# Adaptive-norm hybrid layers: bidirectional retention, gated convolution and feed-forward networks

A Trainium2 kernel in Tile, and a series of changes to it. Each change is traced through the code, then its result is given.

The kernel runs a retention layer and a gated-convolution layer, each followed by a feed-forward network, over 1024 tokens; most matmul operands are split into high and low float32r parts and multiplied with three matmuls. TensorE accumulates in eight PSUM banks (tag "p"), VectorE, ScalarE and GpSimd form splits, norms and Strassen-style combinations, and intermediate results go through DRAM tiles such as `k_d` and `u_d`. SBUF is shared by tag: 38 slots "u", 13 "t", 6 "e" in the first phase and then 12 "l". Side work (operands, scores, modulation columns, output rows) waits in the deque `hooks`, and `unit_done` emits the next one or more of them between products. The place where a hook is emitted fixes its order in the code, from which Tile derives the dependencies and the slot order.

## The inputs

The reference program's inputs, by name, type and shape:

~~~text
x: float32 [1, 1024, 1024]
c: float32 [1, 1024]
ctx: float32 [1, 256, 1024]
c_ctx: float32 [1024]
ada_w: float32 [2, 1024, 6144]
ada_b: float32 [2, 6144]
norm_mix: float32 [2, 1024]
norm_ffn: float32 [2, 1024]
ret_w_qkvg: float32 [1, 1024, 6144]
ret_w_o: float32 [1, 2048, 1024]
conv_w_in: float32 [1, 1024, 3072]
conv_w: float32 [1, 3, 1024]
conv_w_out: float32 [1, 1024, 1024]
ffn_w1: float32 [2, 1024, 2816]
ffn_w3: float32 [2, 1024, 2816]
ffn_w2: float32 [2, 2816, 1024]
final_norm: float32 [1024]
~~~

## The kernel

This version passes the check below.

~~~python
from collections import deque
from contextlib import ExitStack
import numpy as np
import concourse.bass as bass
import concourse.tile as tile
from concourse import mybir
from concourse._compat import with_exitstack
from concourse.masks import make_identity
F32 = mybir.dt.float32
F32R = mybir.dt.float32r
I32 = mybir.dt.int32
AF = mybir.ActivationFunctionType
ALU = mybir.AluOpType
P = 128
D = 1024
T = 1024
CTX = 256
TB = 512
NTB = T // TB
KT = D // P
HEADS = 4
DK = 256
DV = 512
NCH = T // P
NCX = CTX // P
FH = 2816
FT = FH // P
EPS = 1e-6
R_O = ((0, 6), (6, 6), (12, 4))
R_F = ((0, 6), (6, 6), (12, 6), (18, 4))
R_C = ((0, 4), (4, 4))
C_ADAB = 0
C_NMIX = 96
C_NFFN = 112
C_FIN = 128
C_CONV = 136
N_COLS = 160
N_UNITS = 38
N_EXTRA = 6
N_TILES = 13
@with_exitstack
def hybrid_kernel(ctx: ExitStack, tc: tile.TileContext, a: dict):
    nc = tc.nc
    const = ctx.enter_context(tc.tile_pool(name="const", bufs=1))
    up = ctx.enter_context(tc.tile_pool(name="up", bufs=N_UNITS))
    tp = ctx.enter_context(tc.tile_pool(name="tp", bufs=N_TILES))
    sm = ctx.enter_context(tc.tile_pool(name="sm", bufs=4))
    dr = ctx.enter_context(tc.tile_pool(name="dr", bufs=1, space=bass.MemoryType.DRAM))
    pp = ctx.enter_context(
        tc.tile_pool(name="pp", bufs=8, space=bass.MemoryType.PSUM, reuse_waits="tile")
    )
    def unit():
        return up.tile([P, 2, 512], F32R, tag="u", name="u")
    def raw():
        return up.tile([P, 1024], F32, tag="u", name="raw")
    def ttile():
        return tp.tile([P, 512], F32, tag="t", name="tt")
    first_phase = ExitStack()
    extra = {"e": first_phase.enter_context(tc.tile_pool(name="ep", bufs=N_EXTRA))}
    def raw2():
        return extra["e"].tile([P, 1024], F32, tag="e", name="raw2")
    def next_phase():
        first_phase.close()
        extra["l"] = ctx.enter_context(tc.tile_pool(name="lp", bufs=2 * N_EXTRA))
    def ttile2():
        return extra["l"].tile([P, 512], F32, tag="l", name="t2")
    def bank():
        return pp.tile([P, 512], F32, tag="p", name="ps")
    cols = const.tile([P, N_COLS], F32, name="cols")
    nc.sync.dma_start(cols, a["cols"])
    cc = const.tile([P, KT, 2], F32, name="cc")
    nc.sync.dma_start(cc, a["cc"])
    sc = const.tile([P, KT, 2], F32, name="sc")
    nc.scalar.activation(sc, cc, AF.Silu)
    ident = const.tile([P, P], F32, name="ident")
    make_identity(nc, ident)
    ones = const.tile([P, P], F32, name="ones")
    nc.vector.memset(ones, 1.0)
    hooks = deque()
    def unit_done(n=1):
        for _ in range(n):
            if hooks:
                hooks.popleft()()
    def flush():
        while hooks:
            hooks.popleft()()
    def nothing():
        pass
    def split(dst_hi, dst_lo, src, eng=None):
        nc.scalar.copy(dst_hi, src)
        (eng or nc.vector).tensor_sub(dst_lo, src, dst_hi.bitcast(F32))
    def mm3(ps, w_hi, w_lo, x_hi, x_lo, first, last, group=True):
        kw = {} if group else {"skip_group_check": True}
        nc.tensor.matmul(ps, w_hi, x_lo, start=first, stop=False, **kw)
        nc.tensor.matmul(ps, w_lo, x_hi, start=False, stop=False, **kw)
        nc.tensor.matmul(ps, w_hi, x_hi, start=False, stop=last, **kw)
    def rsqrt(dst, v, n):
        s = sm.tile([P, 8], I32, tag="rs_i", name="rs_i")
        nc.vector.tensor_scalar(
            s[:, :n], v.bitcast(I32), 1, None, op0=ALU.logical_shift_right
        )
        nc.vector.tensor_scalar(
            dst.bitcast(I32), s[:, :n], -1, 1597463007, op0=ALU.mult, op1=ALU.add
        )
        for _ in range(3):
            u = sm.tile([P, 8], F32, tag="rs_u", name="rs_u")
            nc.vector.tensor_tensor(u[:, :n], dst, dst, op=ALU.mult)
            nc.vector.scalar_tensor_tensor(
                u[:, :n], u[:, :n], -0.5, v, op0=ALU.mult, op1=ALU.mult
            )
            nc.vector.scalar_tensor_tensor(
                dst, u[:, :n], 1.5, dst, op0=ALU.add, op1=ALU.mult
            )
    def to_scale(s, gain):
        nc.vector.scalar_tensor_tensor(s, s, 1.0, gain, op0=ALU.add, op1=ALU.mult)
    def ada_raw(i, b):
        out = []
        for half in range(2):
            r = raw()
            nc.sync.dma_start(r, a["ada_w"][i, b, :, half * 1024 : (half + 1) * 1024])
            out += [r[:, k * 256 : (k + 1) * 256] for k in range(4)]
        return out
    mods = {
        (i, n): const.tile([P, KT], F32, name=f"ada_{i}_{n}")
        for i, n in ((0, 2), (0, 4), (0, 3), (0, 5), (1, 1), (1, 0), (1, 2), (1, 4), (1, 3), (1, 5))
    }
    gains = {(0, 4): C_NFFN, (1, 1): C_NMIX + 8, (1, 4): C_NFFN + 8}
    todo = deque((i, n, b) for i, n in mods for b in range(4))
    def ada_next():
        if not todo:
            return
        i, n, b = todo.popleft()
        r = ada_raw(i, n * 4 + b)
        box = []
        def rows(k0, k1):
            if k0 == 0:
                box.append(ttile()[:, :256])
                nc.vector.tensor_scalar(box[0], r[0], sc[:, 0, 0:1], None, op0=ALU.mult)
            for kt in range(max(k0, 1), k1):
                nc.vector.scalar_tensor_tensor(
                    box[0], r[kt], sc[:, kt, 0:1], box[0], op0=ALU.mult, op1=ALU.add
                )
        def over_partitions():
            ps = bank()
            for j in range(2):
                nc.tensor.matmul(
                    ps[:, j : j + 1], box[0][:, j * P : (j + 1) * P], ones[:, 0:1],
                    start=True, stop=True,
                )
            o = C_ADAB + i * 48 + n * 8 + b * 2
            out = mods[i, n][:, b * 2 : b * 2 + 2]
            nc.vector.tensor_tensor(out, ps[:, :2], cols[:, o : o + 2], op=ALU.add)
            if (i, n) in gains:
                to_scale(out, cols[:, gains[i, n] + b * 2 : gains[i, n] + b * 2 + 2])
        hooks.extend([nothing] + [lambda k=k: rows(k, k + 2) for k in range(0, KT, 2)])
        hooks.extend([nothing, over_partitions])
    def urgent(work):
        hooks.extendleft(reversed(work))
    def ada_both(i, chunk, mid=nothing):
        cps = bank()
        for half in range(2):
            ps = bank()
            for e in range(2):
                r = ada_raw(i, chunk * 4 + half * 2 + e)
                for kt in range(KT):
                    nc.tensor.matmul(
                        ps[:2, e * 256 : (e + 1) * 256], sc[:, kt], r[kt],
                        start=kt == 0, stop=kt == KT - 1,
                    )
            row = ttile()
            nc.scalar.copy(row[:2], ps[:2])
            if half == 0:
                mid()
            for n in range(4):
                c = half * 4 + n
                nc.tensor.transpose(
                    cps[:, 2 * c : 2 * c + 2], row[:2, n * P : (n + 1) * P], ident[:2, :2]
                )
        out = const.tile([P, KT, 2], F32, name=f"adab_{i}_{chunk}")
        o = C_ADAB + i * 48 + chunk * 8
        nc.vector.tensor_tensor(
            out, cps[:, : 2 * KT].rearrange("p (k v) -> p k v", v=2),
            cols[:, o : o + 8].unsqueeze(2).to_broadcast([P, KT, 2]), op=ALU.add,
        )
        return out
    def sq_add(acc, h, first, n=512, eng=nc.vector):
        if first:
            nc.scalar.activation(acc[:, :n], h, AF.Square)
        else:
            s = ttile()
            nc.scalar.activation(s[:, :n], h, AF.Square)
            eng.tensor_tensor(acc[:, :n], acc[:, :n], s[:, :n], op=ALU.add)
    def rstd_diag(acc, n):
        nb = n // P
        ps = bank()
        for j in range(nb):
            nc.tensor.matmul(
                ps[:, j : j + 1], acc[:, j * P : (j + 1) * P], ones[:, 0:1],
                start=True, stop=True,
            )
        v = sm.tile([P, 8], F32, tag="rs_v", name="rs_v")
        nc.vector.tensor_scalar(
            v[:, :nb], ps[:, :nb], 1.0 / D, EPS, op0=ALU.mult, op1=ALU.add
        )
        y = sm.tile([P, 8], F32, tag="rs_y", name="rs_y")
        rsqrt(y[:, :nb], v[:, :nb], nb)
        dg = ttile()
        for j in range(nb):
            nc.vector.tensor_scalar(
                dg[:, j * P : (j + 1) * P], ident, y[:, j : j + 1], None, op0=ALU.mult
            )
        return dg
    def spread(dg, n):
        rb = bank()
        nc.tensor.matmul(rb[:, :n], ones, dg[:, :n], start=True, stop=True)
        return rb
    def modulated(dst_hi, dst_lo, h, s, sh, rb, n, eng=None):
        nc.vector.scalar_tensor_tensor(
            h, h, s, rb[:, :n], op0=ALU.mult, op1=ALU.mult
        )
        if eng is None:
            nc.scalar.activation(dst_hi, h, AF.Identity, bias=sh)
            nc.vector.scalar_tensor_tensor(
                dst_lo, h, sh, dst_hi.bitcast(F32), op0=ALU.add, op1=ALU.subtract
            )
        else:
            nc.scalar.activation(h, h, AF.Identity, bias=sh)
            split(dst_hi, dst_lo, h, eng)
    def load_raw(src, nk, alloc=raw):
        out = []
        for j in range(2):
            r = alloc()
            nc.sync.dma_start(r[:, : nk * P], src[:, j * nk * P : (j + 1) * nk * P])
            out.append(r)
        return out
    def load_pair(src, nk, other=()):
        raws = load_raw(src, nk)
        out = {}
        u, used = None, 4
        for j in range(2):
            kt = 0
            while kt < nk:
                if used == 4:
                    u, used = unit(), 0
                n = min(4 - used, nk - kt)
                s = slice(used * P, (used + n) * P)
                split(
                    u[:, 0, s], u[:, 1, s], raws[j][:, kt * P : (kt + n) * P],
                    nc.gpsimd if len(out) // 4 in other else nc.vector,
                )
                for k in range(n):
                    c = slice((used + k) * P, (used + k + 1) * P)
                    out[kt + k, j] = (u[:, 0, c], u[:, 1, c])
                used += n
                kt += n
        return out
    def product(xs, w, nk, tb, j):
        ps = bank()
        for kt in range(nk):
            x = xs[kt, tb]
            mm3(ps, *w[kt, j], x[:, 0], x[:, 1], kt == 0, kt == nk - 1)
        return ps
    def linear(xs, nk, blocks, tokens_first=False, between=None, pops=1):
        def one(w, tb, consume):
            for j in range(2):
                consume(j, tb, product(xs, w, nk, tb, j), False)
                unit_done(pops)
        ws = {}
        def weights(n):
            if n < len(blocks) and n not in ws:
                src = blocks[n][0]
                ws[n] = src if isinstance(src, dict) else load_pair(src, nk)
        weights(0)
        if tokens_first:
            for tb in range(NTB):
                for n, (_, consume, *_) in enumerate(blocks):
                    weights(n + 1)
                    one(ws[n], tb, consume)
                if between is not None:
                    between(tb)
        else:
            for n, (_, consume, *_) in enumerate(blocks):
                weights(n + 1)
                for tb in range(NTB):
                    one(ws[n], tb, consume)
    def from_dram(xs, src, k0, n, tbs=range(NTB)):
        for tb in tbs:
            for k in range(n):
                if (k, tb) not in xs:
                    t = ttile()
                    nc.sync.dma_start(t, src(k0 + k, tb))
                    x = unit()
                    split(x[:, 0], x[:, 1], t)
                    xs[k, tb] = x
    S_X = {4: "21-11", 5: "22", 2: "11", 3: "12-22", 1: "11+22", 6: "11+12", 7: "21+22"}
    S_W = {4: "22", 5: "11+12", 2: "21+22", 3: "11", 1: "11+22", 6: "21-11", 7: "12-22"}
    S_ORDER = (4, 5, 2, 3, 1, 6, 7)
    S_AHEAD = 4
    def combined(parts, name, eng):
        if len(name) == 2:
            return parts[name]
        t = ttile()
        op = ALU.add if name[2] == "+" else ALU.subtract
        eng.tensor_tensor(t, parts[name[:2]], parts[name[3:]], op=op)
        return t
    def s_operand(xs, b, n, kt):
        name = S_X[n]
        parts = {f"{i + 1}{j + 1}": (kt + 4 * i, j) for i in range(2) for j in range(2)}
        if name in parts and parts[name] in xs:
            return xs[parts[name]]
        t = combined(
            {k: b[v] for k, v in parts.items()}, name, nc.gpsimd if kt % 2 else nc.vector
        )
        u = unit()
        split(u[:, 0], u[:, 1], t)
        return u
    def strassen(xc, blocks, tail, alloc=raw):
        seq = [(p, n) for p in range(len(blocks)) for n in S_ORDER]
        raws, ws = {}, {}
        def load(p):
            if p < len(blocks) and p not in raws:
                r = load_raw(blocks[p][0], KT, alloc)
                raws[p] = {
                    f"{j + 1}{i + 1}": r[j][:, i * 512 : (i + 1) * 512]
                    for i in range(2) for j in range(2)
                }
        def weight(i):
            if i < len(seq):
                p, n = seq[i]
                t = combined(raws[p], S_W[n], nc.vector)
                u = unit()
                split(u[:, 0], u[:, 1], t)
                ws[i] = u
        ahead = [lambda: load(0)] + [lambda i=i: weight(i) for i in range(S_AHEAD)]
        return ahead, lambda: strassen_products(xc, blocks, tail, seq, ws, load, weight)
    def strassen_products(xc, blocks, tail, seq, ws, load, weight):
        banks, m = {}, {}
        for i, (p, n) in enumerate(seq):
            consume = blocks[p][1]
            if n == S_ORDER[0]:
                load(p + 1)
                blocks[p][2]()
            if i == len(seq) - tail[0]:
                tail[1]()
            while i not in ws:
                hooks.popleft()()
            weight(i + S_AHEAD)
            first = {4: "v", 5: "z", 1: "x", 6: "y"}.get(n)
            where = first or {2: "v", 3: "z", 7: "x"}[n]
            if first:
                banks[where] = bank()
            ps, w = banks[where], ws.pop(i)
            for kt in range(4):
                c = slice(kt * P, (kt + 1) * P)
                x = xc[n][kt]
                mm3(
                    ps, w[:, 0, c], w[:, 1, c], x[:, 0], x[:, 1],
                    first is not None and kt == 0, kt == 3, False,
                )
            if n in (4, 5, 1):
                m[n] = ttile()
                nc.scalar.copy(m[n], ps)
            if n == 2:
                consume(1, 0, ps, False)
            if n == 3:
                consume(0, 1, ps, False)
                nc.vector.tensor_sub(m[4], m[4], m[5])
                nc.vector.tensor_add(m[5], m[4], ps)
                nc.vector.tensor_sub(m[5], m[5], banks["v"])
            if n == 1:
                nc.vector.tensor_add(m[5], m[5], m[1])
            if n == 6:
                nc.vector.tensor_add(m[5], m[5], ps)
                consume(1, 1, m[5], True)
            if n == 7:
                nc.vector.tensor_add(m[4], m[4], ps)
                consume(0, 0, m[4], True)
            unit_done()
    def spilled(name, *counts, shape=(P, 512)):
        if not counts:
            return dr.tile(list(shape), F32, name=name)
        return [spilled(f"{name}_{i}", *counts[1:], shape=shape) for i in range(counts[0])]
    q_d = spilled("q_d", HEADS, 2, NTB)
    k_d = spilled("k_d", HEADS, (NCH + NCX) // 2)
    v_d = spilled("v_d", HEADS, NCH + NCX)
    g_d = spilled("g_d", HEADS, NCH)
    s_d = spilled("s_d", HEADS, NTB)
    og_d = spilled("og_d", HEADS, NTB, shape=(P, 4, 512))
    u_d = spilled("u_d", FT, NTB)
    h_d = spilled("h_d", KT, NTB)
    def piece(src):
        out = []
        for e in range(2):
            r = raw2()
            nc.sync.dma_start(r, src[:, e * 1024 : (e + 1) * 1024])
            out += [r[:, :512], r[:, 512:]]
        return out
    def in_parts(src):
        u = unit()
        split(u[:, 0], u[:, 1], src)
        return u
    ct = [ttile() for _ in range(KT // 2)]
    for t, src in zip(ct, a["cxT"]):
        nc.scalar.dma_start(t, src)
    ch = [ct[kt // 2][:, (kt % 2) * CTX : (kt % 2 + 1) * CTX] for kt in range(KT)]
    acc = ttile()
    for kt, h in enumerate(ch):
        sq_add(acc, h, kt == 0, CTX)
    box = {}
    s1 = ada_both(0, 1, lambda: box.update(dg=rstd_diag(acc, CTX)))
    to_scale(s1, cols[:, C_NMIX : C_NMIX + 8].unsqueeze(2).to_broadcast([P, KT, 2]))
    ctx_blocks = [a["w_kc"][0, j] for j in range(2)]
    ctx_blocks += [a["w_v"][h // 2, h % 2] for h in range(HEADS)]
    c_raws, c_ws = {}, {}
    def ctx_load(n):
        if n < 2 * len(ctx_blocks):
            c_raws[n] = piece(ctx_blocks[n // 2][n % 2])
    def ctx_weight(b, kt):
        if b < len(ctx_blocks):
            c_ws[b, kt] = in_parts(c_raws[2 * b + kt // 4][kt % 4])
    def middle():
        rb = spread(box["dg"], CTX)
        for kt, h in enumerate(ch):
            nc.vector.scalar_tensor_tensor(
                h, h, s1[:, kt, 1:2], rb[:, :CTX], op0=ALU.mult, op1=ALU.mult
            )
        ctx_load(0)
        ctx_load(1)
        for kt in range(4):
            ctx_weight(0, kt)
    sh1 = ada_both(0, 0, middle)
    ac = {}
    for kt, h in enumerate(ch):
        if kt % 2 == 0:
            x = unit()
        ac[kt] = x[:, :, (kt % 2) * CTX : (kt % 2 + 1) * CTX]
        sh = sh1[:, kt, 1:2]
        nc.scalar.activation(ac[kt][:, 0], h, AF.Identity, bias=sh)
        nc.vector.scalar_tensor_tensor(
            ac[kt][:, 1], h, sh, ac[kt][:, 0].bitcast(F32), op0=ALU.add, op1=ALU.subtract
        )
    xr = [raw() for _ in range(KT)]
    xt = {(kt, tb): xr[kt][:, tb * TB : (tb + 1) * TB] for kt in range(KT) for tb in range(NTB)}
    xc = {n: {} for n in S_ORDER}
    def load_x(tb):
        for kt in range(KT):
            nc.sync.dma_start(xt[kt, tb], a["xT"][kt, tb])
    def x_hooks(tb):
        box = {}
        def sq(k2):
            if k2 == 0:
                box["acc"] = ttile()
            for kt in (2 * k2, 2 * k2 + 1):
                sq_add(box["acc"], xt[kt, tb], kt == 0, TB, nc.gpsimd)
        def diag():
            box["dg"] = rstd_diag(box["acc"], TB)
        def mod(k2):
            if k2 == 0:
                box["rb"] = spread(box["dg"], TB)
            for kt in (2 * k2, 2 * k2 + 1):
                h = xt[kt, tb]
                nc.vector.scalar_tensor_tensor(
                    h, h, s1[:, kt, 0:1], box["rb"], op0=ALU.mult, op1=ALU.mult
                )
                nc.scalar.activation(h, h, AF.Identity, bias=sh1[:, kt, 0:1])
        out = [lambda k2=k2: sq(k2) for k2 in range(4)] + [diag]
        return out + [lambda k2=k2: mod(k2) for k2 in range(4)]
    def x_operand(n, kt):
        xc[n][kt] = s_operand({}, xt, n, kt)
    def operand_hooks(n):
        return [lambda kt=kt: x_operand(n, kt) for kt in range(4)]
    kdec = const.tile([P, HEADS, NCH + NCX, 2], F32, name="kdec")
    nc.scalar.dma_start(kdec, a["kdec"])
    odec = const.tile([P, HEADS, 2], F32, name="odec")
    nc.scalar.dma_start(odec, a["odec"])
    lg = [
        [float(np.float32(np.log1p(-np.exp2(-e - h)))) for e in (5.0, 5.5)]
        for h in range(HEADS)
    ]
    steps = NCX + NCH
    vs, qh, kh, sh, st, s_hl, part, loaded, gates = {}, {}, {}, {}, {}, {}, {}, {}, {}
    ss = [sm.tile([P, NCH], F32, name=f"ss{h}", bufs=1) for h in range(HEADS)]
    ys = [sm.tile([P, NCH], F32, name=f"ys{h}", bufs=1) for h in range(HEADS)]
    def chunk(n, d):
        return NCH + n if n < NCX else (n - NCX if d == 0 else NCH + NCX - 1 - n)
    def get(key, src):
        if key not in loaded:
            t = ttile()
            nc.sync.dma_start(t, src)
            loaded[key] = t
    def load_update(h, n, d):
        c = chunk(n, d)
        get(("k", h, c // 2, d), k_d[h][c // 2])
        get(("v", h, c), v_d[h][c])
    def load_read(h, n, d):
        c = chunk(n, d)
        for m in range(2):
            get(("q", h, c // 4, m), q_d[h][m][c // 4])
        if d == 0:
            get(("s", h, c // 4), s_d[h][c // 4])
            get(("v", h, c), v_d[h][c])
    def value(h, c):
        if (h, c) not in vs:
            v = loaded["v", h, c]
            t = unit()
            nc.scalar.copy(t[:, 0], v)
            nc.gpsimd.tensor_sub(t[:, 1], v, t[:, 0].bitcast(F32))
            vs[h, c] = t
    def prepare_update(h, n, d):
        c = chunk(n, d)
        k = loaded["k", h, c // 2, d][:, (c % 2) * DK : (c % 2 + 1) * DK]
        kd = kdec[:, h, c, d : d + 1]
        t = tp.tile([P, 2, DK], F32R, tag="t", name="kh")
        nc.scalar.activation(t[:, 0], k, AF.Copy, scale=kd)
        nc.vector.scalar_tensor_tensor(
            t[:, 1], k, kd, t[:, 0].bitcast(F32), op0=ALU.mult, op1=ALU.subtract
        )
        kh[h, n, d] = t
        value(h, c)
    def prepare_read(h, n, d):
        if d == 0:
            value(h, chunk(n, d))
    def prepare_queries(h, n, d):
        c = chunk(n, d)
        if (h, c // 4) not in qh:
            qh[h, c // 4] = []
            for m in range(2):
                t = unit()
                split(t[:, 0], t[:, 1], loaded["q", h, c // 4, m])
                qh[h, c // 4].append(t)
        if d == 0 and (h, c // 4) not in sh:
            t = unit()
            split(t[:, 0], t[:, 1], loaded["s", h, c // 4])
            sh[h, c // 4] = t
    def update(h, n, d):
        c = chunk(n, d)
        if n == 0:
            st[d] = [bank(), bank()]
        v, k = vs[h, c], kh[h, n, d]
        for m in range(2):
            mm3(
                st[d][m], k[:, 0, m * P : (m + 1) * P], k[:, 1, m * P : (m + 1) * P],
                v[:, 0], v[:, 1], n == 0, True, n == 0,
            )
        if n >= NCX - 1:
            f = float(np.exp((n - NCX + 1) * P * lg[h][d]))
            s_hl[d] = []
            for m in range(2):
                s = unit()
                nc.scalar.activation(s[:, 0], st[d][m], AF.Copy, scale=f)
                nc.vector.scalar_tensor_tensor(
                    s[:, 1], st[d][m], f, s[:, 0].bitcast(F32),
                    op0=ALU.mult, op1=ALU.subtract,
                )
                s_hl[d].append(s)
    def read(h, n, d):
        c = chunk(n, d)
        q = qh[h, c // 4]
        t0 = slice((c % 4) * P, (c % 4 + 1) * P)
        ops = bank()
        for m in range(2):
            mm3(
                ops, q[m][:, 0, t0], q[m][:, 1, t0],
                s_hl[d][m][:, 0], s_hl[d][m][:, 1], m == 0, m == 1 and d == 1,
            )
        if d == 0:
            v, s = vs[h, c], sh[h, c // 4]
            mm3(ops, s[:, 0, t0], s[:, 1, t0], v[:, 0], v[:, 1], False, True)
        od = odec[:, h, d : d + 1]
        if (h, c) not in part:
            ob = ttile2()
            nc.scalar.activation(ob, ops, AF.Copy, scale=od)
            part[h, c] = ob
            return
        o = part[h, c]
        nc.vector.scalar_tensor_tensor(o, ops, od, o, op0=ALU.mult, op1=ALU.add)
        sq = ttile()
        nc.scalar.activation(sq, o, AF.Square, accum_out=ss[h][:, c : c + 1])
    def rms(h):
        vv = sm.tile([P, 8], F32, tag="rs_v", name="rs_v")
        nc.vector.tensor_scalar(vv, ss[h], 1.0 / DV, EPS, op0=ALU.mult, op1=ALU.add)
        rsqrt(ys[h], vv, NCH)
    def gate(h, c):
        if c < NCH:
            gt = ttile()
            nc.sync.dma_start(gt, g_d[h][c])
            gates[h, c] = gt
    def finish(h, c):
        gt = gates[h, c]
        nc.vector.scalar_tensor_tensor(
            gt, part[h, c], ys[h][:, c : c + 1], gt, op0=ALU.mult, op1=ALU.mult
        )
        ot = bank()
        for b in range(4):
            nc.tensor.transpose(ot[:, b * P : (b + 1) * P], gt[:, b * P : (b + 1) * P], ident)
        og = ttile()
        nc.scalar.copy(og, ot)
        t0 = (c % 4) * P
        nc.scalar.dma_start(
            og_d[h][c // 4][:, :, t0 : t0 + P], og.rearrange("p (b t) -> p b t", b=4)
        )
        gate(h, c + 2)
    def og_of(k, tb):
        return og_d[k // 4][tb][:, k % 4]
    seq = [(None, (0, 0))]
    for h in range(HEADS):
        for n in range(1, steps):
            nxt = (h, n) if n < steps - 1 else ((h + 1, 0) if h + 1 < HEADS else None)
            seq.append(((h, n) if n >= NCX else None, nxt))
    def ahead(i, on_read, on_update, d):
        if i < len(seq):
            if seq[i][0] is not None:
                on_read(*seq[i][0], d)
            if seq[i][1] is not None:
                on_update(*seq[i][1], d)
    def start():
        for i in range(3):
            for d in range(2):
                ahead(i, load_read, load_update, d)
        for d in range(2):
            ahead(0, prepare_read, prepare_update, d)
    def no_update(h, n, d):
        pass
    def ctx_out(b, t, ps):
        out = ttile()
        nc.scalar.copy(out, ps)
        if b >= 2:
            nc.scalar.dma_start(v_d[b - 2][NCH + t], out)
            return
        for e in range(2):
            nc.scalar.dma_start(
                k_d[2 * b + e][NCH // 2][:, t * DK : (t + 1) * DK], out[:, e * DK : (e + 1) * DK]
            )
    def ctx_layer(tail):
        load_x(0)
        ctx_load(2)
        load_x(1)
        for kt in range(4, KT):
            ctx_weight(0, kt)
        for b in range(len(ctx_blocks)):
            ps = [bank() for _ in range(NCX)]
            if b == len(ctx_blocks) - 1:
                urgent(tail)
            for kt in range(KT):
                if kt % 4 == 0:
                    ctx_load(2 * b + 3 + kt // 4)
                ctx_weight(b + 1, kt)
                w = c_ws.pop((b, kt))
                for t in range(NCX):
                    x = ac[kt][:, :, t * P : (t + 1) * P]
                    mm3(ps[t], x[:, 0], x[:, 1], w[:, 0], w[:, 1], kt == 0, kt == KT - 1)
                if kt % 2 == 1:
                    unit_done(2 if b > 1 and kt % 4 == 1 else 1)
            for t in range(NCX):
                ctx_out(b, t, ps[t])
    T_ORDER = (4, 2, 6, 3, 5, 1, 7)
    T_PIECE = {4: "22", 2: "21", 6: "11", 5: "12"}
    def by_tokens(blocks):
        seq = [(p, n) for p in range(len(blocks)) for n in T_ORDER]
        raws, ws = {}, {}
        def load(i):
            if i < len(seq) and seq[i][1] in T_PIECE:
                p, n = seq[i]
                name = T_PIECE[n]
                raws[p, name] = piece(blocks[p][0][int(name[0]) - 1, int(name[1]) - 1])
        def weight(i, kt):
            if i < len(seq):
                p, n = seq[i]
                parts = {k: r[kt] for (b, k), r in raws.items() if b == p}
                ws[i, kt] = in_parts(combined(parts, S_W[n], nc.vector))
        def loads():
            load(0)
            load(1)
        ahead = [loads] + [lambda kt=kt: weight(0, kt) for kt in range(4)]
        return ahead, lambda at={}: by_tokens_products(blocks, seq, ws, load, weight, at)
    def by_tokens_products(blocks, seq, ws, load, weight, at):
        banks, pa, pb = {}, {}, {}
        for i, (p, n) in enumerate(seq):
            if i in at:
                at[i]()
            load(i + 2)
            while len(xc[n]) < 4 or len(ws) < 4:
                hooks.popleft()()
            consume = blocks[p][1]
            w = [ws.pop((i, kt)) for kt in range(4)]
            for t in range(4):
                weight(i + 1, t)
                own = n in (4, 6, 3, 1)
                if own:
                    banks[t] = bank()
                ps = banks[t]
                for kt in range(4):
                    x = xc[n][kt][:, :, t * P : (t + 1) * P]
                    mm3(
                        ps, x[:, 0], x[:, 1], w[kt][:, 0], w[kt][:, 1],
                        own and kt == 0, kt == 3, False,
                    )
                if n == 4:
                    pa[t] = ttile()
                    nc.scalar.copy(pa[t], ps)
                if n == 2:
                    consume(1, t, ps, False)
                    pb[t] = ttile()
                    nc.vector.tensor_sub(pb[t], pa[t], ps)
                if n in (6, 3, 1):
                    nc.vector.tensor_add(pb[t], pb[t], ps)
                if n in (3, 7):
                    nc.vector.tensor_add(pa[t], pa[t], ps)
                if n == 5:
                    consume(0, 4 + t, ps, False)
                    nc.vector.tensor_sub(pa[t], pa[t], ps)
                if n == 1:
                    consume(1, 4 + t, pb[t], True)
                if n == 7:
                    consume(0, t, pa[t], True)
                unit_done()
            blocks[p][2](n)
    def turned(h, c0, k2):
        ps = bank()
        for e in range(2):
            for m in range(2):
                o = e * DK + m * P
                nc.tensor.transpose(ps[:, o : o + P], k2[m][:, e * P : (e + 1) * P], ident)
        t = ttile()
        nc.scalar.copy(t, ps)
        nc.scalar.dma_start(k_d[h][c0 // 2], t)
    def scores(h, tb, qs, ks):
        ps = bank()
        for c in range(4):
            o = c * P
            for m in range(2):
                nc.tensor.matmul(
                    ps[:, o : o + P], ks[m][:, o : o + P], qs[m][:, o : o + P],
                    start=m == 0, stop=m == 1,
                )
        t = ttile()
        nc.vector.tensor_tensor(
            t.rearrange("p (c i) -> p c i", c=4), ps.rearrange("p (c i) -> p c i", c=4),
            mask[:, h].unsqueeze(1).to_broadcast([P, 4, P]), op=ALU.mult,
        )
        nc.scalar.dma_start(s_d[h][tb], t)
    rope = {}
    def load_rope():
        rope["t"] = [raw(), raw()]
        for e in range(2):
            nc.scalar.dma_start(rope["t"][e], a["rope"][:, e])
        mask_t = ttile()
        nc.scalar.dma_start(mask_t, a["mask"])
        rope["mask"] = mask_t.rearrange("p (h i) -> p h i", h=HEADS)
    def rotary(alloc, done):
        early = {}
        def consume(j, tb, ps, own):
            cos, sin = (r[:, tb * TB : (tb + 1) * TB] for r in rope["t"])
            if not own:
                early[tb] = ttile(), ttile()
                for t, f in zip(early[tb], (cos, sin)):
                    nc.vector.tensor_tensor(t, ps, f, op=ALU.mult)
                return
            c, s = early.pop(tb)
            t = ttile()
            nc.gpsimd.tensor_tensor(t, ps, sin if j else cos, op=ALU.mult)
            nc.gpsimd.tensor_tensor(ps, ps, cos if j else sin, op=ALU.mult)
            r = alloc()
            out = [r[:, :TB], r[:, TB:]]
            if j:
                nc.vector.tensor_sub(out[0], c, t)
                nc.vector.tensor_add(out[1], s, ps)
            else:
                nc.vector.tensor_sub(out[0], t, s)
                nc.vector.tensor_add(out[1], ps, c)
            done(tb, out)
        return consume
    def head_blocks(h):
        qs = {}
        def queries(tb, out):
            qs[tb] = out
            for m in range(2):
                nc.scalar.dma_start(q_d[h][m][tb], out[m])
        def keys(tb, ks):
            hooks.append(nothing)
            hooks.append(lambda: scores(h, tb, qs[tb], ks))
            for e in range(2):
                part = [k[:, e * 2 * P : (e + 1) * 2 * P] for k in ks]
                hooks.append(lambda e=e, part=part: turned(h, tb * 4 + e * 2, part))
        return [
            (a["w_q"][h], rotary(raw2, queries), nothing),
            (a["w_k"][h], rotary(raw, keys), nothing),
        ]
    def valued(p):
        def consume(j, c, ps, own):
            t = ps
            if not own:
                t = ttile()
                nc.scalar.copy(t, ps)
            nc.scalar.dma_start(v_d[2 * p + j][c], t)
        return consume
    def gated(p):
        def consume(j, c, ps, own):
            t = ps if own else ttile()
            nc.scalar.activation(t, ps, AF.Silu)
            nc.scalar.dma_start(g_d[2 * p + j][c], t)
        return consume
    def between(n):
        if n in (4, 6, 5, 7):
            ada_next()
    for tb in range(NTB):
        hooks.extend(x_hooks(tb))
        for n in ((4, 2), (6, 3, 5, 1, 7))[tb]:
            hooks.extend(operand_hooks(n))
    v_ahead, v_products = by_tokens(
        [(a["w_v"][p], valued(p), between if p else lambda n: None) for p in range(2)]
    )
    qk_ahead, qk_products = strassen(
        xc, [x for h in range(HEADS) for x in head_blocks(h)], (S_AHEAD, lambda: urgent(g_ahead)), raw2
    )
    g_ahead, g_products = by_tokens([(a["w_g"][p], gated(p), between) for p in range(2)])
    last = 2 * len(T_ORDER) - 1
    def close():
        flush()
        next_phase()
        start()
    ctx_layer(v_ahead)
    v_products({last - 1: load_rope, last: lambda: urgent(qk_ahead)})
    mask = rope["mask"]
    qk_products()
    rope.clear()
    g_products({last: close})
    flush()
    xs_first = {}
    for i, (r, _) in enumerate(seq):
        for d in range(2):
            ahead(i, read, update, d)
            ahead(i + 1, prepare_read, prepare_update, d)
            ahead(i + 2, prepare_queries, no_update, d)
            ahead(i + 3, load_read, load_update, d)
            unit_done()
            if i == len(seq) - 3 + d:
                from_dram(xs_first, og_of, 0, 3 + 3 * d, (0,))
        if r is not None and r[1] == steps - 1:
            h = r[0]
            rms(h)
            for c in range(2):
                gate(h, c)
            hooks.append(nothing)
            hooks.extend(lambda h=h, c=c: finish(h, c) for c in range(NCH))
    n_first = R_O[0][1]
    w_first = load_pair(a["w_o"][:, : n_first * 256], n_first)
    from_dram(xs_first, og_of, 0, n_first)
    first = {}
    for n in range(4):
        first[n // 2, n % 2] = product(xs_first, w_first, n_first, n // 2, n % 2)
        unit_done(3 if n == 0 else 2)
    flush()
    H = {}
    def out_proj(src, ranges, w, gate, consume, residual, keep=True, pre=None, early=None):
        accs = [ttile() for _ in range(NTB)]
        o = 0
        for r, (k0, n) in enumerate(ranges):
            final = r == len(ranges) - 1
            blocks = []
            for pr in range(4):
                def add(j, tb, ps, _, pr=pr, r=r, final=final):
                    kt = pr * 2 + j
                    if j == 0 and tb == 0 and not final:
                        ada_next()
                    if r == 0:
                        H[kt, tb] = ttile2() if kt < N_EXTRA else ttile()
                        nc.sync.dma_start(H[kt, tb], residual(kt, tb))
                    h = H[kt, tb]
                    nc.vector.scalar_tensor_tensor(
                        h, ps, gate[:, kt : kt + 1], h, op0=ALU.mult, op1=ALU.add
                    )
                    if final:
                        sq_add(accs[tb], h, kt == 0)
                        if keep:
                            nc.scalar.dma_start(h_d[kt][tb], h)
                blocks.append([w[:, o : o + n * 256], add])
                o += n * 256
            if r == 0 and pre is not None:
                xs, ready = pre
                for (tb, j), ps in ready.items():
                    blocks[0][1](j, tb, ps, False)
                blocks.pop(0)
            else:
                xs = early if r == 0 and early is not None else {}
                blocks[0][0] = load_pair(blocks[0][0], n)
                from_dram(xs, src, k0, n)
            def between(tb):
                flush()
                box = []
                def diag():
                    box.append(rstd_diag(accs[tb], TB))
                def tiles():
                    consume(tb, spread(box[0], TB))
                hooks.extend([diag] + [nothing] * (1 - tb) + [tiles])
            linear(xs, n, blocks, final, between if final else None, 1 if final else 2)
    def h_of(kt, tb):
        return h_d[kt][tb]
    def u_of(k, tb):
        return u_d[k][tb]
    def modulator(xs, s, sh):
        def consume(tb, rb):
            for kt in range(KT):
                x = unit()
                modulated(
                    x[:, 0], x[:, 1], H[kt, tb], s[:, kt : kt + 1], sh[:, kt : kt + 1], rb, TB,
                    nc.gpsimd if kt % 3 == 1 else nc.vector,
                )
                xs[kt, tb] = x
        return consume
    def up_layer(xs, blocks, n_plain, tail):
        tiles = dict(H)
        xc = {}
        def operand(n):
            xc[n] = [s_operand(xs, tiles, n, kt) for kt in range(4)]
        hooks.extend(lambda n=n: operand(n) for n in (4, 3, 1, 6))
        linear(xs, KT, blocks[:n_plain], True)
        flush()
        for n in (5, 2, 7):
            operand(n)
        ahead, products = strassen(xc, blocks[n_plain:], (7, lambda: hooks.extend(tail)))
        for f in ahead:
            f()
        products()
        flush()
    def ffn(i, xs, consume, keep):
        sv = {}
        def pair(pr):
            def act(j, tb, ps, own):
                t = ps if own else ttile()
                nc.scalar.activation(t, ps, AF.Silu)
                sv[pr, j, tb] = t
            def mul(j, tb, ps, own):
                t = sv.pop((pr, j, tb))
                nc.vector.tensor_tensor(t, t, ps, op=ALU.mult)
                nc.scalar.dma_start(u_d[pr * 2 + j][tb], t)
            return [(a["w1"][i, pr], act, ada_next if pr % 2 else nothing), (a["w3"][i, pr], mul, nothing)]
        early = {}
        n = R_F[0][1]
        tail = [
            lambda: from_dram(early, u_of, 0, 4, (0,)),
            lambda: from_dram(early, u_of, 0, n, (0,)),
            lambda: from_dram(early, u_of, 0, n),
        ]
        up_layer(xs, [x for pr in range(FT // 2) for x in pair(pr)], 2, tail)
        out_proj(u_of, R_F, a[f"w2_{i}"], mods[i, 5], consume, h_of, keep, early=early)
    fx = {}
    out_proj(
        og_of, R_O, a["w_o"], mods[0, 2], modulator(fx, mods[0, 4], mods[0, 3]),
        lambda kt, tb: a["xT"][kt, tb], pre=(xs_first, first),
    )
    xs = {}
    ffn(0, fx, modulator(xs, mods[1, 1], mods[1, 0]), True)
    def conv_tap(k, ft):
        o = C_CONV + k * 8 + ft
        return cols[:, o : o + 1]
    cx = {}
    def conv_blocks(pr):
        def gates_c(j, tb, ps, own):
            t = ps
            if not own:
                t = ttile()
                nc.scalar.copy(t, ps)
            cx[pr, j, tb] = t
        def gated_x(j, tb, ps, own):
            t = cx[pr, j, tb]
            nc.vector.tensor_tensor(t, t, ps, op=ALU.mult)
        def conv(j, tb, ps, own):
            ft = pr * 2 + j
            y = ttile()
            x, other = cx[pr, j, tb], cx[pr, j, 1 - tb]
            nc.scalar.activation(y, x, AF.Copy, scale=conv_tap(1, ft))
            pieces = [(0, y[:, 1:], x[:, : TB - 1]), (2, y[:, : TB - 1], x[:, 1:])]
            if tb == 0:
                pieces.append((2, y[:, TB - 1 :], other[:, :1]))
            else:
                pieces.append((0, y[:, :1], other[:, TB - 1 :]))
            for k, dst, src in pieces:
                nc.vector.scalar_tensor_tensor(
                    dst, src, conv_tap(k, ft), dst, op0=ALU.mult, op1=ALU.add
                )
            nc.vector.tensor_tensor(y, y, ps, op=ALU.mult)
            nc.scalar.dma_start(u_d[ft][tb], y)
        return [
            (a["w_ci"][1, pr], gates_c, nothing), (a["w_ci"][2, pr], gated_x, nothing),
            (a["w_ci"][0, pr], conv, nothing),
        ]
    early = {}
    n = R_C[0][1]
    tail = [
        lambda: from_dram(early, u_of, 0, n, (0,)),
        lambda: from_dram(early, u_of, 0, n),
    ]
    up_layer(xs, [x for pr in range(4) for x in conv_blocks(pr)], 2, tail)
    fx = {}
    out_proj(
        u_of, R_C, a["w_co"], mods[1, 2], modulator(fx, mods[1, 4], mods[1, 3]), h_of, early=early
    )
    def result(tb, rb):
        for kt in range(KT):
            t = ttile()
            nc.vector.scalar_tensor_tensor(
                t, H[kt, tb], cols[:, C_FIN + kt : C_FIN + kt + 1], rb,
                op0=ALU.mult, op1=ALU.mult,
            )
            nc.sync.dma_start(a["outT"][kt * P : (kt + 1) * P, tb * TB : (tb + 1) * TB], t)
    ffn(1, fx, result, False)
    flush()
def _constants():
    tok = np.arange(T)
    n = DK // 4
    freqs = (10000.0 ** (-np.arange(n) / n)).astype(np.float32)
    ang = np.concatenate(
        [pos.astype(np.float32)[None] * freqs[:, None] for pos in (tok // 64, tok % 64)]
    ).astype(np.float64)
    rope = np.stack([np.cos(ang), np.sin(ang)], axis=1)
    h = np.arange(HEADS)
    lf = np.log1p(-np.exp2(-5.0 - h)).astype(np.float32).astype(np.float64)
    lb = np.log1p(-np.exp2(-5.5 - h)).astype(np.float32).astype(np.float64)
    scale = DK**-0.5
    p = np.arange(P)
    kdec = np.zeros((P, HEADS, NCH + NCX, 2), np.float64)
    for c in range(NCH):
        i = (c * P + p)[:, None]
        kdec[:, :, c, 0] = np.exp(-(i + 1) * lf) * scale
        kdec[:, :, c, 1] = np.exp((i - T) * lb) * scale
    for c in range(NCX):
        i = (c * P + p)[:, None]
        kdec[:, :, NCH + c, 0] = np.exp((CTX - 1 - i) * lf) * scale
        kdec[:, :, NCH + c, 1] = np.exp(i * lb) * scale
    odec = np.stack([np.exp((p[:, None] + 1) * lf), np.exp((P - p[:, None]) * lb)], axis=2)
    j, i = p[:, None, None], p[None, None, :]
    both = np.where(j < i, 1.0, np.where(j == i, 2.0, np.exp((j - i) * (lf + lb)[None, :, None])))
    mask = both * np.exp(-(j + 1) * lf[None, :, None]) * scale
    return {
        "rope": rope.astype(np.float32),
        "kdec": kdec.astype(np.float32),
        "odec": odec.astype(np.float32),
        "mask": mask.astype(np.float32).reshape(P, -1),
    }
def _blocks(w, nk):
    return w.reshape(nk, P, -1, 2, P).transpose(2, 1, 3, 0, 4).reshape(-1, P, nk * 256)
def _col(v):
    return v.reshape(-1, KT, P).transpose(2, 0, 1).reshape(P, -1)
def _layout(i):
    w = i["ret_w_qkvg"][0]
    perm = np.arange(DK).reshape(2, 2, DK // 4).transpose(1, 0, 2).reshape(-1)
    wq = [w[:, h * DK : (h + 1) * DK][:, perm] for h in range(HEADS)]
    wk = [w[:, D + h * DK : D + (h + 1) * DK][:, perm] for h in range(HEADS)]
    def pieces(x):
        x = x.reshape(2, 4, P, -1, 2, 512).transpose(3, 4, 0, 2, 1, 5)
        return x.reshape(-1, 2, 2, P, 2048)
    def rows(w2, ranges):
        return np.concatenate(
            [
                _blocks(w2[k0 * P : (k0 + n) * P], n).transpose(1, 0, 2).reshape(P, -1)
                for k0, n in ranges
            ], axis=1,
        )
    arrays = {
        "xT": i["x"][0].reshape(NTB, TB, KT, P).transpose(2, 0, 3, 1),
        "cxT": i["ctx"][0].reshape(CTX, KT // 2, 2, P).transpose(1, 3, 2, 0)
        .reshape(KT // 2, P, 2 * CTX),
        "cc": np.stack([_col(i["c"][0]), _col(i["c_ctx"])], axis=2),
        "cols": np.concatenate(
            [_col(i["ada_b"]), _col(i["norm_mix"]), _col(i["norm_ffn"]), _col(i["final_norm"]),
             _col(i["conv_w"][0])], axis=1,
        ),
        "ada_w": np.stack(
            [x.reshape(KT, P, -1, 256).transpose(2, 1, 0, 3).reshape(-1, P, KT * 256)
             for x in i["ada_w"]]
        ),
        "w_q": np.concatenate([_blocks(x, KT) for x in wq]),
        "w_k": np.concatenate([_blocks(x, KT) for x in wk]),
        "w_kc": pieces(np.concatenate(wk, axis=1)),
        "w_v": pieces(w[:, 2 * D : 4 * D]),
        "w_g": pieces(w[:, 4 * D :]),
        "w_o": rows(i["ret_w_o"][0], R_O),
        "w1": np.stack([_blocks(x, KT) for x in i["ffn_w1"]]),
        "w3": np.stack([_blocks(x, KT) for x in i["ffn_w3"]]),
        "w2_0": rows(i["ffn_w2"][0], R_F),
        "w2_1": rows(i["ffn_w2"][1], R_F),
        "w_ci": _blocks(i["conv_w_in"][0], KT).reshape(3, 4, P, KT * 256),
        "w_co": rows(i["conv_w_out"][0], R_C),
    }
    arrays.update(_constants())
    return {k: np.ascontiguousarray(v) for k, v in arrays.items()}
def kernel(**inputs):
    import concourse.bacc as bacc
    from concourse.bass_utils import run_bass_kernel_spmd
    given = _layout({k: np.asarray(v) for k, v in inputs.items()})
    nc = bacc.Bacc("TRN2", target_bir_lowering=False, num_devices=1)
    arrays, aps = {}, {}
    for name, v in given.items():
        arrays[f"in_{name}"] = v
        aps[name] = nc.dram_tensor(
            f"in_{name}", v.shape, mybir.dt.from_np(v.dtype), kind="ExternalInput"
        ).ap()
    aps["outT"] = nc.dram_tensor("out_T", (D, T), F32, kind="ExternalOutput").ap()
    with tile.TileContext(nc) as tc:
        hybrid_kernel(tc, aps)
    r = run_bass_kernel_spmd(nc, [arrays], core_ids=[0])
    return np.ascontiguousarray(r.results[0]["out_T"].T)[None]
~~~

## The check

Each version is built for the chip and then run in the instruction-level simulator with its race detector on. The run must end, and the outputs must be finite and agree with the reference within bounds. A version can fail by a data race (a PSUM bank conflict among them), a semaphore race, a deadlock, NaN or inf, wrong values, a read of memory that it has not written, or a refusal by the build. The simulator fills memory that was never written with NaN and refuses most reads of bytes that still belong to an earlier tile. Tile gives a tile its slot at its first write; tiles of one tag take their slots in the order in which the code first writes them, while other ready work may be reordered; a deadlock over slots is found when the kernel is built.

## Change 1, to the kernel above

~~~diff
--- before.py
+++ after.py
@@ -463,8 +463,10 @@
                     h, h, s1[:, kt, 0:1], box["rb"], op0=ALU.mult, op1=ALU.mult
                 )
                 nc.scalar.activation(h, h, AF.Identity, bias=sh1[:, kt, 0:1])
-        out = [lambda k2=k2: sq(k2) for k2 in range(4)] + [diag]
-        return out + [lambda k2=k2: mod(k2) for k2 in range(4)]
+        return (
+            [lambda k2=k2: sq(k2) for k2 in range(4)],
+            [nothing, diag, nothing, nothing] + [lambda k2=k2: mod(k2) for k2 in range(4)],
+        )
     def x_operand(n, kt):
         xc[n][kt] = s_operand({}, xt, n, kt)
     def operand_hooks(n):
@@ -485,7 +487,7 @@
         return NCH + n if n < NCX else (n - NCX if d == 0 else NCH + NCX - 1 - n)
     def get(key, src):
         if key not in loaded:
-            t = ttile()
+            t = ttile2() if key[0] == "v" else ttile()
             nc.sync.dma_start(t, src)
             loaded[key] = t
     def load_update(h, n, d):
@@ -602,17 +604,20 @@
         gate(h, c + 2)
     def og_of(k, tb):
         return og_d[k // 4][tb][:, k % 4]
-    seq = [(None, (0, 0))]
+    seq = [(None, [(0, n) for n in range(NCX)])]
     for h in range(HEADS):
-        for n in range(1, steps):
-            nxt = (h, n) if n < steps - 1 else ((h + 1, 0) if h + 1 < HEADS else None)
-            seq.append(((h, n) if n >= NCX else None, nxt))
+        for n in range(NCX, steps):
+            if n < steps - 1:
+                nxt = [(h, n)]
+            else:
+                nxt = [(h + 1, m) for m in range(NCX)] if h + 1 < HEADS else []
+            seq.append(((h, n), nxt))
     def ahead(i, on_read, on_update, d):
         if i < len(seq):
             if seq[i][0] is not None:
                 on_read(*seq[i][0], d)
-            if seq[i][1] is not None:
-                on_update(*seq[i][1], d)
+            for u in seq[i][1]:
+                on_update(*u, d)
     def start():
         for i in range(3):
             for d in range(2):
@@ -760,15 +765,17 @@
             t = ttile()
             nc.gpsimd.tensor_tensor(t, ps, sin if j else cos, op=ALU.mult)
             nc.gpsimd.tensor_tensor(ps, ps, cos if j else sin, op=ALU.mult)
-            r = alloc()
-            out = [r[:, :TB], r[:, TB:]]
-            if j:
-                nc.vector.tensor_sub(out[0], c, t)
-                nc.vector.tensor_add(out[1], s, ps)
-            else:
-                nc.vector.tensor_sub(out[0], t, s)
-                nc.vector.tensor_add(out[1], ps, c)
-            done(tb, out)
+            def sums():
+                r = alloc()
+                out = [r[:, :TB], r[:, TB:]]
+                if j:
+                    nc.vector.tensor_sub(out[0], c, t)
+                    nc.vector.tensor_add(out[1], s, ps)
+                else:
+                    nc.vector.tensor_sub(out[0], t, s)
+                    nc.vector.tensor_add(out[1], ps, c)
+                done(tb, out)
+            urgent([nothing, sums])
         return consume
     def head_blocks(h):
         qs = {}
@@ -777,11 +784,10 @@
             for m in range(2):
                 nc.scalar.dma_start(q_d[h][m][tb], out[m])
         def keys(tb, ks):
-            hooks.append(nothing)
-            hooks.append(lambda: scores(h, tb, qs[tb], ks))
-            for e in range(2):
-                part = [k[:, e * 2 * P : (e + 1) * 2 * P] for k in ks]
-                hooks.append(lambda e=e, part=part: turned(h, tb * 4 + e * 2, part))
+            def both():
+                for e in range(2):
+                    turned(h, tb * 4 + e * 2, [k[:, e * 2 * P : (e + 1) * 2 * P] for k in ks])
+            hooks.extend([lambda: scores(h, tb, qs[tb], ks), both])
         return [
             (a["w_q"][h], rotary(raw2, queries), nothing),
             (a["w_k"][h], rotary(raw, keys), nothing),
@@ -803,10 +809,13 @@
     def between(n):
         if n in (4, 6, 5, 7):
             ada_next()
-    for tb in range(NTB):
-        hooks.extend(x_hooks(tb))
-        for n in ((4, 2), (6, 3, 5, 1, 7))[tb]:
-            hooks.extend(operand_hooks(n))
+    (sq0, mod0), (sq1, mod1) = x_hooks(0), x_hooks(1)
+    hooks.extend(sq0 + mod0)
+    for f, g in zip(sq1, operand_hooks(4)):
+        hooks.extend([f, g])
+    hooks.extend(operand_hooks(2) + mod1)
+    for n in T_ORDER[2:]:
+        hooks.extend(operand_hooks(n))
     v_ahead, v_products = by_tokens(
         [(a["w_v"][p], valued(p), between if p else lambda n: None) for p in range(2)]
     )
@@ -816,7 +825,6 @@
     g_ahead, g_products = by_tokens([(a["w_g"][p], gated(p), between) for p in range(2)])
     last = 2 * len(T_ORDER) - 1
     def close():
-        flush()
         next_phase()
         start()
     ctx_layer(v_ahead)
@@ -825,8 +833,8 @@
     qk_products()
     rope.clear()
     g_products({last: close})
-    flush()
     xs_first = {}
+    n_first = R_O[0][1]
     for i, (r, _) in enumerate(seq):
         for d in range(2):
             ahead(i, read, update, d)
@@ -834,7 +842,9 @@
             ahead(i + 2, prepare_queries, no_update, d)
             ahead(i + 3, load_read, load_update, d)
             unit_done()
-            if i == len(seq) - 3 + d:
+            if i == len(seq) - 5 + d:
+                if d == 0:
+                    w_first = load_pair(a["w_o"][:, : n_first * 256], n_first)
                 from_dram(xs_first, og_of, 0, 3 + 3 * d, (0,))
         if r is not None and r[1] == steps - 1:
             h = r[0]
@@ -843,8 +853,6 @@
                 gate(h, c)
             hooks.append(nothing)
             hooks.extend(lambda h=h, c=c: finish(h, c) for c in range(NCH))
-    n_first = R_O[0][1]
-    w_first = load_pair(a["w_o"][:, : n_first * 256], n_first)
     from_dram(xs_first, og_of, 0, n_first)
     first = {}
     for n in range(4):
~~~

The change defers the rotary sums, regroups the hooks, moves loaded "v" tiles to `ttile2`, does both context updates of a head in one step, loads `w_first` earlier and drops two flushes. Two things are to be checked: whether "v" and `part` tiles can share the slots of tag "l" without a cycle, and whether every hook that writes `k_d` or `s_d` runs before `start` loads them.

Tag "l" has `2 * N_EXTRA` = 12 slots. A "v" tile is read only in `value`; loads run three entries ahead and `prepare_update` one, so at most four "v" tiles are held between entries. `part` adds eight per head. When a head ends, 8 + 4 fill all 12. The next head's first `part` tile waits, but `value` under `ahead(i + 1, ...)` reads a tile already loaded, and `finish(h, 0)` reads an old `part` and a `gt` requested right after `rms(h)`. Neither needs a newer "l" tile, so slots come back and no circle closes.

`qk_products` starts with 11 hooks queued. Each head queues 12 (eight for `sums`, four for `scores` and `both`) against 14 `unit_done` calls. After 56 products only two key `sums` and three `g_ahead` weights remain. The `while` of `by_tokens_products` runs these five at i = 0, and that index's four `unit_done` calls run the last `scores`, `both`, `scores`, `both`. `close` runs at i = 13, so every write of `k_d` and `s_d` precedes `start`; only `ada_next` hooks are left.

Verdict: it passes the check.

Result: the version passed the check.

## Change 2, to the kernel above

~~~diff
--- before.py
+++ after.py
@@ -760,15 +760,17 @@
             t = ttile()
             nc.gpsimd.tensor_tensor(t, ps, sin if j else cos, op=ALU.mult)
             nc.gpsimd.tensor_tensor(ps, ps, cos if j else sin, op=ALU.mult)
-            r = alloc()
-            out = [r[:, :TB], r[:, TB:]]
-            if j:
-                nc.vector.tensor_sub(out[0], c, t)
-                nc.vector.tensor_add(out[1], s, ps)
-            else:
-                nc.vector.tensor_sub(out[0], t, s)
-                nc.vector.tensor_add(out[1], ps, c)
-            done(tb, out)
+            def sums():
+                r = alloc()
+                out = [r[:, :TB], r[:, TB:]]
+                if j:
+                    nc.vector.tensor_sub(out[0], c, t)
+                    nc.vector.tensor_add(out[1], s, ps)
+                else:
+                    nc.vector.tensor_sub(out[0], t, s)
+                    nc.vector.tensor_add(out[1], ps, c)
+                done(tb, out)
+            urgent([nothing, sums])
         return consume
     def head_blocks(h):
         qs = {}
~~~

The change moves the final sums of `rotary`, with their `alloc` and `done` calls, into a hook queued at the front behind one `nothing`. Two things are to be checked: whether query tiles of tag "e" are released by `scores` without a cycle through later `raw2` loads, and whether the operands kept for `sums` leave tag "t" enough of its 13 slots for the next block's products.

Eleven hooks are queued when `qk_products` starts. Each head adds 16 (eight for `sums`, eight from `keys`) against 14 `unit_done` calls. Ahead of `scores` for head 2, tb 1 stand 11 + 32 + 21 and the five of `g_ahead`: 69 against 56 products leave 13. In `g_products` the `while` takes five, i = 0 and 1 take eight, so this `scores` is emitted at i = 2.

At `loads` five query tiles sit in tag "e" and four `raw2` are wanted. `scores` for (1, 1) and (2, 0) return two slots. Three query tiles, both halves of "22" and half of "21" now fill all six; the other half of "21" waits. Tile (2, 1) needs its `scores`, whose `bank()` follows in tag "p" the bank first written from `weight(2, 0)`, "21-11". Piece "11" follows the waiting half in tag "e". Head 3's `scores` come later, and the held pieces have readers needing "11" or the missing half. The circle closes.

In tag "t" two pending `sums` keep eight tiles; `m[4]`, a weight sum, `box[0]` and the mask tile make 12 of 13, which fits.

Verdict: it deadlocks.

Result: the version deadlocked.

~~~text
DeadlockException: Deadlock detected!
Tile raw2_3821 (needed by I-3822, InstDMACopy from kernel.py::395) is waiting for a slot of tag 'e' of pool 'ep' (bufs=6); all of that tag's slots are held by raw2_3416, raw2_3745, raw2_3770, raw2_3815, raw2_3817, raw2_3819.
If the tiles on a line above must be live at the same time, raise bufs= for their tag or give some of them another tag.
  line 1102, in kernel: with tile.TileContext(nc) as tc:
~~~

## Change 3, to the kernel above

~~~diff
--- before.py
+++ after.py
@@ -260,11 +260,11 @@
             x = xs[kt, tb]
             mm3(ps, *w[kt, j], x[:, 0], x[:, 1], kt == 0, kt == nk - 1)
         return ps
-    def linear(xs, nk, blocks, tokens_first=False, between=None, pops=1):
+    def linear(xs, nk, blocks, tokens_first=False, between=None):
         def one(w, tb, consume):
             for j in range(2):
                 consume(j, tb, product(xs, w, nk, tb, j), False)
-                unit_done(pops)
+                unit_done()
         ws = {}
         def weights(n):
             if n < len(blocks) and n not in ws:
@@ -340,8 +340,8 @@
             if n == S_ORDER[0]:
                 load(p + 1)
                 blocks[p][2]()
-            if i == len(seq) - tail[0]:
-                tail[1]()
+            if i == len(seq) - S_AHEAD:
+                tail()
             while i not in ws:
                 hooks.popleft()()
             weight(i + S_AHEAD)
@@ -811,7 +811,7 @@
         [(a["w_v"][p], valued(p), between if p else lambda n: None) for p in range(2)]
     )
     qk_ahead, qk_products = strassen(
-        xc, [x for h in range(HEADS) for x in head_blocks(h)], (S_AHEAD, lambda: urgent(g_ahead)), raw2
+        xc, [x for h in range(HEADS) for x in head_blocks(h)], lambda: urgent(g_ahead), raw2
     )
     g_ahead, g_products = by_tokens([(a["w_g"][p], gated(p), between) for p in range(2)])
     last = 2 * len(T_ORDER) - 1
@@ -861,8 +861,6 @@
             for pr in range(4):
                 def add(j, tb, ps, _, pr=pr, r=r, final=final):
                     kt = pr * 2 + j
-                    if j == 0 and tb == 0 and not final:
-                        ada_next()
                     if r == 0:
                         H[kt, tb] = ttile2() if kt < N_EXTRA else ttile()
                         nc.sync.dma_start(H[kt, tb], residual(kt, tb))
@@ -893,7 +891,9 @@
                 def tiles():
                     consume(tb, spread(box[0], TB))
                 hooks.extend([diag] + [nothing] * (1 - tb) + [tiles])
-            linear(xs, n, blocks, final, between if final else None, 1 if final else 2)
+            linear(xs, n, blocks, final, between if final else None)
+            if not final:
+                ada_next()
     def h_of(kt, tb):
         return h_d[kt][tb]
     def u_of(k, tb):
@@ -918,7 +918,7 @@
         flush()
         for n in (5, 2, 7):
             operand(n)
-        ahead, products = strassen(xc, blocks[n_plain:], (7, lambda: hooks.extend(tail)))
+        ahead, products = strassen(xc, blocks[n_plain:], lambda: hooks.extend(tail))
         for f in ahead:
             f()
         products()
@@ -934,7 +934,7 @@
                 t = sv.pop((pr, j, tb))
                 nc.vector.tensor_tensor(t, t, ps, op=ALU.mult)
                 nc.scalar.dma_start(u_d[pr * 2 + j][tb], t)
-            return [(a["w1"][i, pr], act, ada_next if pr % 2 else nothing), (a["w3"][i, pr], mul, nothing)]
+            return [(a["w1"][i, pr], act, ada_next), (a["w3"][i, pr], mul, nothing)]
         early = {}
         n = R_F[0][1]
         tail = [
@@ -982,8 +982,8 @@
             nc.vector.tensor_tensor(y, y, ps, op=ALU.mult)
             nc.scalar.dma_start(u_d[ft][tb], y)
         return [
-            (a["w_ci"][1, pr], gates_c, nothing), (a["w_ci"][2, pr], gated_x, nothing),
-            (a["w_ci"][0, pr], conv, nothing),
+            (a["w_ci"][1, pr], gates_c, ada_next), (a["w_ci"][2, pr], gated_x, nothing),
+            (a["w_ci"][0, pr], conv, ada_next),
         ]
     early = {}
     n = R_C[0][1]
~~~

The change drops the `pops` argument, starts every `strassen` tail at `S_AHEAD`, and moves `ada_next` from `add` to range ends, every w1 block and two conv blocks. Two things are to be checked: whether every column of each `mods` tile is written before `out_proj` or `modulator` reads it, and whether raws held by pending `ada_next` hooks leave enough slots of tag "u".

`todo` holds 40 entries, four per `mods` tile; entry b writes columns 2b and 2b + 1. `between` issues 12. Two range ends in the first `out_proj` make 14. In `ffn(0, ...)` the first w1 block goes through `linear`, which ignores the third field; the ten in `strassen` make 24, which completes `mods[1, 0]`. Three range ends make 27. Seven convolution calls lie in `strassen`: 34. The one non-final range of `R_C` makes 35.

`mods[1, 3]` takes entries 33 to 36. Entry 36, columns 6 and 7, is still in `todo` when the final range runs `modulator(fx, mods[1, 4], mods[1, 3])`, so `flush` has no hook for it. At kt = 6 `nc.scalar.activation(h, h, AF.Identity, bias=sh)` reads column 6, which has never been written.

In `out_proj` a call's seven hooks drain within the next range's products. Its two raws stand beside 12 operands, six weight units and two weight raws, 22 of 38, so tag "u" has room there. The unwritten bias column is what breaks.

Verdict: it reads memory that it has not written, or goes out of bounds.

Result: the version read memory that it had not written, or went out of bounds.

~~~text
RuntimeError: Attempt to read data for sbuf tensor ada_1_3_96 (id: 19) accessed memory that's uninitialized
~~~

## Change 4, to the kernel above

~~~diff
--- before.py
+++ after.py
@@ -260,11 +260,11 @@
             x = xs[kt, tb]
             mm3(ps, *w[kt, j], x[:, 0], x[:, 1], kt == 0, kt == nk - 1)
         return ps
-    def linear(xs, nk, blocks, tokens_first=False, between=None, pops=1):
+    def linear(xs, nk, blocks, tokens_first=False, between=None):
         def one(w, tb, consume):
             for j in range(2):
                 consume(j, tb, product(xs, w, nk, tb, j), False)
-                unit_done(pops)
+                unit_done()
         ws = {}
         def weights(n):
             if n < len(blocks) and n not in ws:
@@ -340,8 +340,8 @@
             if n == S_ORDER[0]:
                 load(p + 1)
                 blocks[p][2]()
-            if i == len(seq) - tail[0]:
-                tail[1]()
+            if i == len(seq) - S_AHEAD:
+                tail()
             while i not in ws:
                 hooks.popleft()()
             weight(i + S_AHEAD)
@@ -811,7 +811,7 @@
         [(a["w_v"][p], valued(p), between if p else lambda n: None) for p in range(2)]
     )
     qk_ahead, qk_products = strassen(
-        xc, [x for h in range(HEADS) for x in head_blocks(h)], (S_AHEAD, lambda: urgent(g_ahead)), raw2
+        xc, [x for h in range(HEADS) for x in head_blocks(h)], lambda: urgent(g_ahead), raw2
     )
     g_ahead, g_products = by_tokens([(a["w_g"][p], gated(p), between) for p in range(2)])
     last = 2 * len(T_ORDER) - 1
@@ -893,7 +893,9 @@
                 def tiles():
                     consume(tb, spread(box[0], TB))
                 hooks.extend([diag] + [nothing] * (1 - tb) + [tiles])
-            linear(xs, n, blocks, final, between if final else None, 1 if final else 2)
+            linear(xs, n, blocks, final, between if final else None)
+            if not final:
+                ada_next()
     def h_of(kt, tb):
         return h_d[kt][tb]
     def u_of(k, tb):
@@ -918,7 +920,7 @@
         flush()
         for n in (5, 2, 7):
             operand(n)
-        ahead, products = strassen(xc, blocks[n_plain:], (7, lambda: hooks.extend(tail)))
+        ahead, products = strassen(xc, blocks[n_plain:], lambda: hooks.extend(tail))
         for f in ahead:
             f()
         products()
@@ -934,7 +936,7 @@
                 t = sv.pop((pr, j, tb))
                 nc.vector.tensor_tensor(t, t, ps, op=ALU.mult)
                 nc.scalar.dma_start(u_d[pr * 2 + j][tb], t)
-            return [(a["w1"][i, pr], act, ada_next if pr % 2 else nothing), (a["w3"][i, pr], mul, nothing)]
+            return [(a["w1"][i, pr], act, ada_next), (a["w3"][i, pr], mul, nothing)]
         early = {}
         n = R_F[0][1]
         tail = [
@@ -982,8 +984,8 @@
             nc.vector.tensor_tensor(y, y, ps, op=ALU.mult)
             nc.scalar.dma_start(u_d[ft][tb], y)
         return [
-            (a["w_ci"][1, pr], gates_c, nothing), (a["w_ci"][2, pr], gated_x, nothing),
-            (a["w_ci"][0, pr], conv, nothing),
+            (a["w_ci"][1, pr], gates_c, ada_next), (a["w_ci"][2, pr], gated_x, nothing),
+            (a["w_ci"][0, pr], conv, ada_next),
         ]
     early = {}
     n = R_C[0][1]
~~~

The change drops the `pops` argument, starts every `strassen` tail at `S_AHEAD`, and adds `ada_next` calls at range ends, every w1 block and two conv blocks, keeping those in `add`. Two things are to be checked: whether raws held by pending `ada_next` hooks leave enough slots of tag "u" in `out_proj`, and whether each `mods` tile is fully written before its first reader.

One `ada_next` loads two raws and queues seven hooks. In the first `out_proj` the first range makes five calls, 35 hooks, against 12 `unit_done` calls: 23 stay. The second adds 35 against 16 and leaves 42, which is six calls and 12 raws. Beside them stand 12 operand units, two weight sets of three and two raws of `load_pair`: 32 of 38. The last range has 8 operands, 8 weight units, 2 raws and the 12, which is 30, and then `between` flushes. In the `out_proj` of `ffn(0, ...)` at most five calls are pending: 30 of 38. Tag "u" suffices.

`between` issues 12 entries, the first `out_proj` brings 22, ten w1 blocks in `strassen` 32, and the next `out_proj` all 40. `mods[0, 5]` (13 to 16) is written by the 12 + 16 `unit_done` calls above, before its gate reads; 17 to 24 are flushed before `modulator` reads `mods[1, 1]` and `mods[1, 0]`. Entries 25 to 40 are written before the convolution, whose calls return at `if not todo:`. Every column precedes its reader.

Verdict: it passes the check.

Result: the version passed the check.

## Change 5, on top of change 4

~~~diff
--- before.py
+++ after.py
@@ -861,8 +861,6 @@
             for pr in range(4):
                 def add(j, tb, ps, _, pr=pr, r=r, final=final):
                     kt = pr * 2 + j
-                    if j == 0 and tb == 0 and not final:
-                        ada_next()
                     if r == 0:
                         H[kt, tb] = ttile2() if kt < N_EXTRA else ttile()
                         nc.sync.dma_start(H[kt, tb], residual(kt, tb))
@@ -936,7 +934,7 @@
                 t = sv.pop((pr, j, tb))
                 nc.vector.tensor_tensor(t, t, ps, op=ALU.mult)
                 nc.scalar.dma_start(u_d[pr * 2 + j][tb], t)
-            return [(a["w1"][i, pr], act, ada_next), (a["w3"][i, pr], mul, nothing)]
+            return [(a["w1"][i, pr], act, ada_next if pr % 2 else nothing), (a["w3"][i, pr], mul, nothing)]
         early = {}
         n = R_F[0][1]
         tail = [
~~~

The change removes the `ada_next` call from `add` in `out_proj` and calls it in `ffn` only for w1 blocks with odd `pr`. Two things are to be checked: whether all columns of `mods[1, 1]` and `mods[1, 0]` are written before the `modulator` of `ffn(0, ...)` reads them, and whether `mods[1, 2]`, `mods[1, 4]`, `mods[1, 3]` and `mods[1, 5]` are complete before their readers.

`todo` holds 40 entries, four per `mods` tile, two columns each. `between` issues 12 and the two range ends of the first `out_proj` make 14. In `ffn(0, ...)` only pr = 1, 3, 5, 7, 9 call `ada_next`: 19. The three non-final ranges of `R_F` make 22. `mods[1, 1]` takes entries 17 to 20 and is complete. `mods[1, 0]` takes 21 to 24, so only columns 0 to 3 have hooks.

In the final range `tiles` calls the `modulator`. At kt = 4 `nc.scalar.activation(h, h, AF.Identity, bias=sh)` reads column 4 of `mods[1, 0]`. Entry 23 is issued only in the convolution blocks, later in the code, so this read finds memory never written.

Seven convolution calls make 29, and the range end of `R_C` 30. `mods[1, 2]` (25 to 28) is complete. `mods[1, 4]` then lacks columns 4 to 7, `mods[1, 3]` has none, and `mods[1, 5]` (37 to 40) is empty when `ffn(1, ...)` gates with it. These are further faults, but their readers follow `ffn(0, ...)`, so the read of `mods[1, 0]` is met first.

Verdict: it reads memory that it has not written, or goes out of bounds.

Result: the version read memory that it had not written, or went out of bounds.

~~~text
RuntimeError: Attempt to read data for sbuf tensor ada_1_0_93 (id: 16) accessed memory that's uninitialized
~~~
